# A change to a kernel

A Trainium2 kernel in raw Bass. Each change is traced through the code before it is run; then its result is given, and at the end why.

## The inputs

From the reference program:

~~~python
D_MODEL = 1024
BATCH = 1
SEQ = 256
DEPTH = 2
EPS = 1e-6
MIX_DIM = D_MODEL
CONV_DIM = MIX_DIM // 2
CONV_GROUPS = 8
CONV_K = 3
LSTM_HEADS = 4
LSTM_DIM = MIX_DIM - CONV_DIM
LSTM_DH = LSTM_DIM // LSTM_HEADS
CHUNK = 128
OFF_XIN = 0
OFF_B = OFF_XIN + CONV_DIM
OFF_C = OFF_B + CONV_DIM
OFF_Q = OFF_C + CONV_DIM
OFF_K = OFF_Q + LSTM_DIM
OFF_V = OFF_K + LSTM_DIM
OFF_O = OFF_V + LSTM_DIM
OFF_IF = OFF_O + LSTM_DIM
IN_COLS = OFF_IF + 2 * LSTM_HEADS
N_MEM = 256
X_HEADS = 4
X_DH = D_MODEL // X_HEADS
P_HEADS = 8
N_KEYS = 128
N_EXPERTS = N_KEYS * N_KEYS
P_QDIM = 256
P_HALF = P_QDIM // 2
TOPK = 16
PEER_BLOCK = 128
kernel_name = 'hybrid_conv_mlstm_peer_block'
_drawn_inputs = setup_inputs
def setup_inputs(seed: int = 0) -> dict:
    key = jax.random.key(seed)
    ks = jax.random.split(key, 24)
    def nrm(k, shape, scale):
        return jax.random.normal(k, shape, jnp.float32) * scale
    x = nrm(ks[0], (BATCH, SEQ, D_MODEL), 1.0)
    mem = nrm(ks[1], (BATCH, N_MEM, D_MODEL), 1.0)
    g_mix = 1.0 + nrm(ks[2], (DEPTH, D_MODEL), 0.02)
    w_in = nrm(ks[3], (DEPTH, D_MODEL, IN_COLS), D_MODEL ** -0.5)
    b_i = nrm(ks[4], (DEPTH, LSTM_HEADS), 0.1)
    b_f = 3.0 + nrm(ks[5], (DEPTH, LSTM_HEADS), 0.1)
    b_if = jnp.concatenate([b_i, b_f], axis=-1)
    conv_w = nrm(ks[6], (DEPTH, CONV_K, CONV_DIM), CONV_K ** -0.5)
    conv_b = nrm(ks[7], (DEPTH, CONV_DIM), 0.02)
    g_head = 1.0 + nrm(ks[8], (DEPTH, LSTM_DIM), 0.02)
    w_out = nrm(ks[9], (DEPTH, MIX_DIM, D_MODEL), MIX_DIM ** -0.5)
    g_xattn = 1.0 + nrm(ks[10], (DEPTH, D_MODEL), 0.02)
    g_mem = 1.0 + nrm(ks[11], (DEPTH, D_MODEL), 0.02)
    w_xq = nrm(ks[12], (DEPTH, D_MODEL, D_MODEL), D_MODEL ** -0.5)
    w_xk = nrm(ks[13], (DEPTH, D_MODEL, D_MODEL), D_MODEL ** -0.5)
    w_xv = nrm(ks[14], (DEPTH, D_MODEL, D_MODEL), D_MODEL ** -0.5)
    w_xo = nrm(ks[15], (DEPTH, D_MODEL, D_MODEL), D_MODEL ** -0.5)
    g_ffn = 1.0 + nrm(ks[16], (DEPTH, D_MODEL), 0.02)
    w_pq = nrm(ks[17], (DEPTH, D_MODEL, P_HEADS * P_QDIM), D_MODEL ** -0.5)
    sub_keys = nrm(ks[18], (DEPTH, P_HEADS, 2, N_KEYS, P_HALF), P_HALF ** -0.5)
    u_experts = nrm(ks[19], (DEPTH, N_EXPERTS, D_MODEL), D_MODEL ** -0.5)
    v_experts = nrm(ks[20], (DEPTH, N_EXPERTS, D_MODEL), 0.25)
    g_final = 1.0 + nrm(ks[21], (D_MODEL,), 0.02)
    return {'x': x, 'mem': mem, 'g_mix': g_mix, 'w_in': w_in, 'b_if': b_if, 'conv_w': conv_w,
            'conv_b': conv_b, 'g_head': g_head, 'w_out': w_out, 'g_xattn': g_xattn, 'g_mem': g_mem,
            'w_xq': w_xq, 'w_xk': w_xk, 'w_xv': w_xv, 'w_xo': w_xo, 'g_ffn': g_ffn, 'w_pq': w_pq,
            'sub_keys': sub_keys, 'u_experts': u_experts, 'v_experts': v_experts, 'g_final': g_final}
def setup_inputs(seed=0):
    import zlib
    import numpy as np
    out = dict(_drawn_inputs(seed))
    spreads = {}
    factors = {'g_xattn': 7.31, 'g_mem': 5.779, 'g_final': 7.542, 'g_ffn': 3.146}
    for name, (base, spread) in spreads.items():
        noise = np.random.default_rng([zlib.crc32(name.encode()), seed]).standard_normal(out[name].shape)
        drawn = base * np.exp(spread * noise) if base else spread * noise
        out[name] = __import__('jax').numpy.asarray(drawn.astype(out[name].dtype))
    for name, factor in factors.items():
        out[name] = (out[name] * factor).astype(out[name].dtype)
    return out
~~~

## The kernel

This version passes the check below. Parts that the changes do not touch are left out, as marked.

~~~python
from contextlib import ExitStack
import concourse.bass as bass
from concourse import mybir
FP32 = mybir.dt.float32
F32R = mybir.dt.float32r
BF16 = mybir.dt.bfloat16
FP16 = mybir.dt.float16
U32 = mybir.dt.uint32
ALU = mybir.AluOpType
ACT = mybir.ActivationFunctionType
AX = mybir.AxisListType
ds = bass.ds
P = 128
D = 1024
KB = D // P
T = 256
# ... lines 17 to 19 left out
EPS = 1e-6
LH = 4
LSTM_SCALE = 128 ** -0.5
XH = 4
X_SCALE = 256 ** -0.5
# ... lines 25 to 27 left out
NKEYS = 128
LOWEST = -3.4028234663852886e38
IN_SLABS, K_SLABS, OUT_SLABS, Q_SLABS, XV_SLABS, XO_SLABS, PQ_SLABS = 28, 8, 8, 8, 8, 8, 16
U_SLABS = V_SLABS = 128
# ... lines 32 to 38 left out
PQ_AT = XO_AT + XO_SLABS
U_AT = PQ_AT + PQ_SLABS
V_AT = U_AT + U_SLABS
SLABS = V_AT + V_SLABS
Z_Q, Z_K, Z_V, Z_O, Z_B, Z_U, Z_C = range(0, IN_SLABS, 4)
Z_ORDER = (12, 16, 20, 24, 0, 8, 4)
RING = 4
IN_EV, K_EV = 0, IN_SLABS
Q_EV = K_EV + K_SLABS
PQ_EV = Q_EV + Q_SLABS
U_EV = PQ_EV + PQ_SLABS
ACT_EVS = U_EV + U_SLABS
# ... lines 51 to 56 left out
N_PARAM = W_IF + KB * 8
USE_MIX, USE_MEM, USE_Y, USE_XATTN, USE_AO, USE_FFN, USES = range(7)
XN_INDEX = {USE_MIX: 0, USE_MEM: 1, USE_Y: 2, USE_XATTN: 3, USE_FFN: 4}
XN_USES = len(XN_INDEX)
PRE_MIX, PRE_FFN = 0, 1
X_PARTS = 4
SUM_MIX, SUM_MEM, SUM_OUT, SUM_XO, SUMS = 0, 3, 6, 12, 18
CHUNKED = 2 * KB
# ... lines 65 to 82 stand in the diff
    def __init__(self, eng, sem):
        self.eng, self.sem, self.n = eng, sem, 0
    def mark(self, ins):
        ins.then_inc(self.sem, 1)
        self.n += 1
    def join(self):
        self.eng.wait_ge(self.sem, self.n)
    def link(self, ins):
# ... lines 91 to 96 left out
def trunk(nc, x, mem, slabs, params, sub_keys, out):
    ctx = ExitStack()
    with ctx:
# ... lines 100 to 103 left out
        def at(name, offset, shape, dt=FP32):
            return nc.alloc_sbuf_tensor_at(name, shape, dt, offset=offset)
        def sb(name, shape, dt=FP32):
# ... lines 107 to 109 left out
            t = at(name, top[0], shape, dt)
            top[0] += (size + 31) // 32 * 32
            assert top[0] <= limit, name
            return t
        raw = sb("raw", [P, RING, D])
        w_hi = sb("w_hi", [P, RING, KB, P], F32R)
# ... lines 116 to 119 left out
        act_2 = sb("act_2", [P, 2, KB, T], F32R)
        act_hi, act_lo = act_2[:, 0], act_2[:, 1]
        y_nat = [at(f"y_nat{b}", act_at + (2 * b + 1) * RING * T * 4, [P, 2, 512]) for b in range(TB)]
        h_in = at("h_in", act_at + RING * T * 4, [P, RING, T])
        hot_col = at("hot_col", x_at, [P, 2, P, 2], FP16)
        hot_row = at("hot_row", x_at + 2048, [P, 2, PARTS, P, 2], FP16)
        h_out = at("h_out", x_at + 6144, [P, H_SLOTS, T])
        early_hi = at("early_hi", x_at, [P, EARLY, T], F32R)
# ... lines 128 to 146 left out
        gate = sb("gate", [P, NKEYS, T])
# ... lines 148 to 222 left out
        ps = ctx.enter_context(nc.psum_tensor("ps", [P, 8, 512], FP32))
# ... lines 224 to 227 left out
        raw_loaded = [sem(f"raw_loaded{j}") for j in range(RING)]
        lo_ready = [sem(f"lo_ready{j}") for j in range(RING)]
        h_stored = [sem(f"h_stored{j}") for j in range(H_SLOTS)]
        h_loaded = [sem(f"h_loaded{j}") for j in range(RING)]
        x_parked, x_back = sem("x_parked"), sem("x_back")
        hi_ready, slab_done = sem("hi_ready"), sem("slab_done")
        act_evac, dve_evac = sem("act_evac"), sem("dve_evac")
        half_out, u_half, u_sum = sem("half_out"), sem("u_half"), sem("u_sum")
# ... lines 236 to 261 left out
        gate_mm, gate_copied = sem("gate_mm"), sem("gate_copied")
# ... lines 263 to 265 left out
        def lo_count(layer, at0, g):
            return layer * (SLABS // RING) + at0 // RING + g + 1
        def settle(eng):
            eng.sem_inc(settled, 1)
        block = ctx.enter_context(nc.Block())
        @block.sync
        def _(sp):
            def load(j, slab):
                sp.dma_start(raw[:, j, :], slab).then_inc(raw_loaded[j], 16)
# ... lines 275 to 280 left out
            def next_slab(layer, at0, g, j):
                sp.wait_ge(lo_ready[j], lo_count(layer, at0, g))
                settle(sp)
                load(j, slabs[ds(layer * SLABS + at0 + g * RING + (j + RING), 1)].rearrange("o p f -> (o p) f"))
            def store_h(layer, g, j, n):
                sp.wait_ge(act_evac, layer * ACT_EVS + U_EV + RING + g * RING + (n + 1))
                settle(sp)
                sp.dma_start(h_park[ds(g * RING + n, 1)].rearrange("o p t -> (o p) t"),
                             h_out[:, j % H_SLOTS, :]).then_inc(h_stored[j % H_SLOTS], 16)
            def load_h(row, j):
                sp.dma_start(h_in[:, j, :], h_park[row].rearrange("o p t -> (o p) t")).then_inc(h_loaded[j], 16)
            for layer in range(DEPTH):
# ... lines 293 to 309 left out
                for j in range(RING):
                    next_slab(layer, U_AT, last, j)
                    store_h(layer, last, (j - H_SLOTS) % RING, j - H_SLOTS)
                    if j == 0:
                        sp.wait_ge(gate_mm, (layer + 1) * GROUPS + 1)
                        settle(sp)
                        for s in range(H_SLOTS):
                            sp.wait_ge(h_stored[s], layer * (U_SLABS // H_SLOTS * 16) + RING // H_SLOTS * 16 + 16)
# ... lines 318 to 322 left out
                for s in range(H_SLOTS):
                    sp.wait_ge(h_stored[s], (layer + 1) * (U_SLABS // H_SLOTS * 16) + 16)
                    settle(sp)
                sp.wait_ge(slab_done, layer * SLABS + V_AT)
# ... lines 327 to 337 left out
                sp.wait_ge(slab_done, layer * SLABS + V_AT + EARLY)
# ... lines 339 to 346 left out
                for j in range(RING if layer < DEPTH - 1 else 0):
                    sp.wait_ge(lo_ready[j], lo_count(layer, V_AT, V_SLABS // RING - 1))
# ... lines 349 to 354 left out
        def _(pool):
# ... lines 356 to 365 left out
            def scale(dst, count, evacs, xns):
                pool.wait_ge(xn_ready, xns)
                pool.wait_ge(act_evac, evacs)
# ... lines 369 to 371 left out
            def sum_halves(layer, at0, squares):
                pool.wait_ge(sq_ready, layer * WHOLE + squares)
                for i, n in enumerate((4, 2, 1)):
# ... lines 375 to 377 left out
                    nc.gpsimd.tensor_tensor(dst, sq[:, 0:n, :], sq[:, n:2 * n, :], ALU.add).then_inc(summed, 1)
            def sum_chunks(layer, at0, chunks):
                for n in range(1, KB - 1):
# ... lines 381 to 383 left out
                    nc.gpsimd.tensor_tensor(sq_sum[:], sq[:, 0, :] if n == 1 else sq_sum[:], sq[:, n, :],
                                            ALU.add).then_inc(summed, 1)
            for layer in range(DEPTH):
                sum_halves(layer, SUM_MIX, 1)
                pool.wait_ge(slab_done, layer * SLABS + 2)
# ... lines 389 to 392 left out
                pool.wait_ge(slab_done, layer * SLABS + XO_AT)
                pool.dma_start(skT[:], sub_keys[ds(layer, 1)].rearrange("o p s k -> (o p) s k")).then_inc(keys_loaded, 16)
# ... lines 395 to 398 left out
                pool.wait_ge(hot_row_ready, (layer + 1) * GROUPS + 1)
                settle(pool)
                pool.dma_start(par[:], params[ds(layer + 1, 1)].rearrange("o p f -> (o p) f")).then_inc(par_loaded, 16)
                pool.wait_ge(gate_copied, (layer + 1) * GROUPS + RING)
# ... lines 403 to 414 left out
                if layer < DEPTH - 1:
                    for j in (1, 2):
                        pool.wait_ge(hi_ready, (layer + 1) * SLABS + j + 1)
                        nc.gpsimd.tensor_tensor(w_lo[:, j].rearrange("p k c -> p (k c)"), raw[:, j, :],
                                                w_hi[:, j].rearrange("p k c -> p (k c)").bitcast(FP32),
                                                ALU.subtract).then_inc(lo_ready[j], 1)
        @block.scalar
        def _(act):
            step = Steps(act, act_step)
            def turn(layer, at0, g, j, evac):
                act.wait_ge(slab_done, layer * SLABS + at0 + g * RING + j + 1)
                if evac is not None:
                    evac(j, g * RING + j).then_inc(half_out, 1)
                act.wait_ge(raw_loaded[j], (layer * (SLABS // RING) + (at0 // RING + 2) + g) * 16)
                nc.scalar.activation(w_hi[:, j].rearrange("p k c -> p (k c)"), raw[:, j, :],
                                     ACT.Copy).then_inc(hi_ready, 1)
            def group(layer, at0, evac=None, slots=range(RING)):
                for j in slots:
                    turn(layer, at0, 0, j, evac)
# ... lines 434 to 439 left out
            def squares(src):
                nc.scalar.activation(sq[:], src[:], ACT.Square, scale=D ** -0.5).then_inc(sq_ready, 1)
# ... lines 442 to 444 left out
            def pre_part(k, g_col):
                nc.scalar.activation(pre_hi[:, k, :], xT[:, k, :], ACT.Copy,
                                     scale=par[:, g_col + k:g_col + k + 1]).then_inc(pre_hi_ready, 1)
            def x_group(layer, at0, ev, pre=None):
                for n in range(KB):
# ... lines 450 to 454 left out
                    nc.scalar.activation(sq[:, n, :], xT[:, n, :], ACT.Square, scale=D ** -0.5).then_inc(sq_chunk, 1)
                turn(layer, at0 + RING, 0, RING - 1, None)
            def operand_hi(layer, use, free_at=None, dst=act_hi, order=(0, 1)):
                if free_at is not None:
                    act.wait_ge(slab_done, layer * SLABS + free_at)
                for i, half in enumerate(order):
                    act.wait_ge(xn_ready, layer * (2 * XN_USES) + 2 * XN_INDEX[use] + i + 1)
                    nc.scalar.activation(dst[:, 4 * half:4 * half + 4], xn[:, 4 * half:4 * half + 4],
                                         ACT.Copy).then_inc(act_hi_ready, 1)
            act.wait_ge(consts, 4)
            nc.scalar.sem_inc(act_evac, RING)
            nc.scalar.sem_inc(gate_copied, RING)
            for s in range(H_SLOTS):
                nc.scalar.sem_inc(h_stored[s], 16)
            def first_hi(j):
                act.wait_ge(raw_loaded[j], 16)
                nc.scalar.activation(w_hi[:, j].rearrange("p k c -> p (k c)"), raw[:, j, :],
                                     ACT.Copy).then_inc(hi_ready, 1)
# ... lines 473 to 476 left out
            for layer in range(DEPTH):
# ... lines 478 to 488 left out
                nc.scalar.activation(wif_hi[:].rearrange("p k c -> p (k c)"), par[:, W_IF:W_IF + KB * 8],
                                     ACT.Copy).then_inc(wif_hi_ready, 1)
# ... lines 491 to 506 left out
                nc.scalar.activation(e_row[:], e_row[:], ACT.Exp, scale=-1.0).then_inc(e_ready, 1)
                group(layer, Z_O, copy_to(zT, Z_O), (2, 3))
                act.wait_ge(arg_ready, layer + 1)
                nc.scalar.activation(arg[:], arg[:], ACT.Exp, scale=-1.0).then_inc(dw_ready, 1)
                act.wait_ge(v_tr, layer + 1)
                nc.scalar.activation(v_nat[:].rearrange("p b h c -> p (b h c)"),
                                     ps[:, 4:6, :].rearrange("p b c -> p (b c)"), ACT.Copy).then_inc(v_nat_ready, 1)
                act.wait_ge(act_evac, layer * ACT_EVS + Z_O + 4 + RING)
# ... lines 515 to 522 left out
                nc.scalar.activation(d2[:].rearrange("p i b h -> p (i b h)"), ps[:, 6, 0:16], ACT.Square,
                                     scale=EPS ** 0.5).then_inc(d2_ready, 1)
                group(layer, Z_C, copy_to(zT, Z_C), (0, 1))
                act.wait_ge(v2_ready, layer + 1)
                nc.scalar.activation(hroot[:], d2[:, 0], ACT.Sqrt).then_inc(hroot_ready, 1)
                group(layer, Z_C, copy_to(zT, Z_C), (2, 3))
                group(layer, K1_AT, slots=(0, 1))
                operand_hi(layer, USE_Y, K1_AT, order=(1, 0))
                group(layer, K1_AT, slots=(2, 3))
# ... lines 532 to 534 left out
                group(layer, K2_AT)
                section(layer, Q_AT, Q_SLABS, copy_to(qT))
                for b in range(TB):
                    act.wait_ge(nmax_ready, layer * TB + b + 1)
                    for i in range(b * XH, (b + 1) * XH):
                        last = nc.scalar.activation(prob[:, i, :], pair(4, 8)[:, i, :], ACT.Exp, bias=nmax[:, i:i + 1],
                                                    scale=X_SCALE, accum_out=rsum[:, i:i + 1])
                    last.then_inc(exp_ready, 1)
                group(layer, XV_AT)
                act.wait_ge(pt_mm, layer + 1)
                nc.scalar.activation(probT[:, 1], pair(6, 4), ACT.Copy).then_inc(pt_act, 1)
                group(layer, XV_AT + RING, slots=(0, 1, 2))
                for half in range(2):
                    act.wait_ge(*((vmem_mm, layer + 1), (slab_done, layer * SLABS + XO_AT))[half])
                    nc.scalar.activation(v_mem[:, 1, half * 512:half * 512 + 512], ps[:, 2 + half, :],
                                         ACT.Copy).then_inc(vmem_act, 1)
                group(layer, XV_AT + RING, slots=(3,))
                for half in range(2):
                    act.wait_ge(xo_mm, layer * 2 + half + 1)
                    nc.scalar.activation(act_hi[:, 4 * half:4 * half + 4], pair(4 + 2 * half, 4),
                                         ACT.Copy).then_inc(act_hi_ready, 1)
                x_group(layer, XO_AT, OUT_SLABS, G_FFN)
                roots(layer * NORMS + NORM_FFN + 1, rstd_pre)
                group(layer, PQ_AT, copy_to(qpT))
                operand_hi(layer, USE_FFN, PQ_AT)
                section(layer, PQ_AT + RING, PQ_SLABS - RING, copy_to(qpT, RING))
                def gelu_out(at0, g, j):
                    act.wait_ge(slab_done, layer * SLABS + U_AT + at0 + g * RING + j + 1)
                    act.wait_ge(h_stored[j % H_SLOTS], (layer * (U_SLABS // H_SLOTS) + at0 // 2 + g * 2 + j // 2) * 16 + 16)
                    nc.scalar.activation(h_out[:, j % H_SLOTS:j % H_SLOTS + 1, :], ps[:, j:j + 1, 0:T],
                                         ACT.Gelu).then_inc(act_evac, 1)
# ... lines 566 to 575 stand in the diff
                                         ps[:, 4:8, :].rearrange("p b c -> p (b c)"), ACT.Copy).then_inc(sc_evac, 1)
                scores_out(0, scores0)
                act.wait_ge(x_parked, layer * 16 + 16)
                settle(act)
                act.wait_ge(act_evac, layer * ACT_EVS + U_EV + RING)
                settle(act)
                experts(0, RING)
                scores_out(1, scores1)
                experts(RING, EXP_AT - RING)
# ... lines 585 to 617 stand in the diff
                for j in range(RING):
                    gelu_out(TAIL_AT, 0, j)
                    if j < EARLY:
                        gated_hi(0, j, early_hi, early_in)
                    else:
                        gated_hi(0, j)
                with act.Fori(0, V_SLABS // RING - 1) as g:
                    for j in range(RING):
                        act.wait_ge(slab_done, layer * SLABS + V_AT + g * RING + j + 1)
                        act.wait_ge(raw_loaded[j], (layer * (SLABS // RING) + (V_AT // RING + 2) + g) * 16)
                        nc.scalar.activation(w_hi[:, j].rearrange("p k c -> p (k c)"), raw[:, j, :],
                                             ACT.Copy).then_inc(hi_ready, 1)
                        gated_hi(g + 1, j)
                def next_layers(j):
                    act.wait_ge(slab_done, layer * SLABS + SLABS - RING + j + 1)
                    act.wait_ge(raw_loaded[j], (layer + 1) * (SLABS // RING * 16) + 16)
                    nc.scalar.activation(w_hi[:, j].rearrange("p k c -> p (k c)"), raw[:, j, :],
                                         ACT.Copy).then_inc(hi_ready, 1)
                last = layer == DEPTH - 1
                def y_out(half):
                    if half == 0:
                        act.wait_ge(y_done, layer * 3 + 2)
                    else:
                        act.wait_ge(slab_done, layer * SLABS + SLABS)
                    nc.scalar.activation(y_nat[1][:, half, :], ps[:, 2 + half, :], ACT.Copy).then_inc(y_act_ready, 1)
                def of_x(m):
                    act.wait_ge(x_ffn, layer * X_PARTS + m + 1)
                    for k in (2 * m, 2 * m + 1):
                        if last:
                            nc.scalar.activation(sq[:, k, :], xT[:, k, :], ACT.Square, scale=D ** -0.5).then_inc(sq_chunk, 1)
# ... lines 648 to 668 left out
        def _(dve):
            step = Steps(dve, dve_step)
            def lo_part(layer, at0, g, j):
                dve.wait_ge(hi_ready, layer * SLABS + at0 + g * RING + j + 1)
                nc.vector.tensor_tensor(w_lo[:, j].rearrange("p k c -> p (k c)"), raw[:, j, :],
                                        w_hi[:, j].rearrange("p k c -> p (k c)").bitcast(FP32),
                                        ALU.subtract).then_inc(lo_ready[j], 1)
            def add_half(layer, dst, j, n, half):
                dve.wait_ge(half_out, layer * HALVES + half + n + 1)
                nc.vector.tensor_tensor(dst[:, ds(n, 1), :], dst[:, ds(n, 1), :], ps[:, j:j + 1, 0:T],
                                        ALU.add).then_inc(act_evac, 1)
# ... lines 680 to 683 left out
            def k_group(layer, at0, first, slots=range(RING)):
                for j in slots:
                    dve.wait_ge(slab_done, layer * SLABS + at0 + j + 1)
                    nc.vector.tensor_copy(kT[:, first + j:first + j + 1, :], ps[:, j:j + 1, 0:T]).then_inc(act_evac, 1)
                    lo_part(layer, at0 + RING, 0, j)
            def group(layer, at0, slots=range(RING)):
                for j in slots:
                    lo_part(layer, at0 + RING, 0, j)
# ... lines 692 to 695 left out
            def x_group(layer, at0, pre=None):
                for n in range(KB):
                    dve.wait_ge(slab_done, layer * SLABS + at0 + n + 1)
# ... lines 699 to 704 left out
            def section(layer, at0, slabs_n, dst, half, first=0):
                with dve.Fori(0, slabs_n // RING) as g:
                    for j in range(RING):
# ... lines 708 to 710 left out
                        nc.vector.tensor_tensor(dst[:, ds(n, 1), :], dst[:, ds(n, 1), :], ps[:, j:j + 1, 0:T],
                                                ALU.add).then_inc(act_evac, 1)
# ... lines 713 to 733 left out
            def first_lo(j):
                dve.wait_ge(hi_ready, j + 1)
                nc.vector.tensor_tensor(w_lo[:, j].rearrange("p k c -> p (k c)"), raw[:, j, :],
                                        w_hi[:, j].rearrange("p k c -> p (k c)").bitcast(FP32),
                                        ALU.subtract).then_inc(lo_ready[j], 1)
# ... lines 739 to 751 left out
            for layer in range(DEPTH):
# ... lines 753 to 777 left out
                nc.vector.tensor_tensor(e_row[:], m_row[:], ps[0:4, 5, T:2 * T], ALU.add).then_inc(eb_ready, 1)
# ... lines 779 to 806 left out
                dve.wait_ge(act_evac, layer * ACT_EVS + Z_U + 4 + RING)
# ... lines 808 to 813 left out
                nc.vector.scalar_tensor_tensor(d2[:, 0], ps[:, 7, 0:8].rearrange("p (b h) -> p b h", b=TB), 1.0 / P, d2[:, 0],
                                               ALU.mult, ALU.add).then_inc(v2_ready, 1)
# ... lines 816 to 838 left out
                dve.wait_ge(act_evac, layer * ACT_EVS + K_EV + RING)
# ... lines 840 to 858 left out
                group(layer, XV_AT)
                dve.wait_ge(pt_mm, layer + 1)
                nc.vector.tensor_copy(probT[:, 0], pair(4, 4)).then_inc(pt_dve, 1)
                group(layer, XV_AT + RING, (0, 1, 2))
                for half in range(2):
                    dve.wait_ge(*((vmem_mm, layer + 1), (slab_done, layer * SLABS + XO_AT))[half])
                    nc.vector.tensor_copy(v_mem[:, 0, half * 512:half * 512 + 512], ps[:, half, :]).then_inc(vmem_dve, 1)
                group(layer, XV_AT + RING, (3,))
# ... lines 867 to 869 left out
                for j in range(RING):
                    add_half(layer, qpT, j, j, PQ_HALF)
                    lo_part(layer, PQ_AT + RING, 0, j)
                operand_lo(layer, USE_FFN)
                section(layer, PQ_AT + RING, PQ_SLABS - RING, qpT, PQ_HALF, RING)
                due = [RING, 0.0]
                def spend(us):
                    due[1] += us
# ... lines 878 to 886 stand in the diff
                    for src, _, v, _ in rows:
                        step.mark(nc.vector.max(v[:, 0:8], src))
                    spend(2 * us)
                    step.join()
                    for src, struck, v, i in rows:
                        nc.vector.max_index(i[:, 0:8], v[:, 0:8], src)
                        step.mark(nc.vector.match_replace(struck, v[:, 0:8], src, LOWEST))
                    spend(4 * us + 0.3)
# ... lines 895 to 901 left out
                for n in range(0, TB * SETS, 2):
                    if n % SETS == 0:
                        dve.wait_ge(sc_evac, layer * TB + n // SETS + 1)
                        settle(dve)
# ... lines 906 to 912 left out
                for b in range(TB):
# ... lines 914 to 916 left out
                    for a0, na, nb in CAND:
                        shape = [P, PH, na, nb]
                        step.mark(nc.vector.tensor_tensor(
                            cand[:, :, first:first + na * nb].rearrange("p h (a b) -> p h a b", a=na),
                            tops[:, :, 0, a0:a0 + na].unsqueeze(3).to_broadcast(shape),
                            tops[:, :, 1, 0:nb].unsqueeze(2).to_broadcast(shape), ALU.add))
# ... lines 923 to 943 left out
                step.mark(nc.vector.scalar_tensor_tensor(a_f[:], by8_u[:], -2.0, by16_u[:], ALU.add, ALU.max))
                step.join()
                step.mark(nc.vector.tensor_tensor(b_at[:], b_f[:], bit_f[:], ALU.add))
                step.mark(nc.vector.scalar_tensor_tensor(a_at[:], at_f[:], float(CAND[2][0] - (N_CAND - CAND[2][1])), a_f[:],
                                                         ALU.add, ALU.max))
                spend(2.2)
                keys = top_i[:].rearrange("p (c s) a -> p c s a", s=2)
                for side, (place, found) in enumerate(((a_at, row_f), (b_at, col_f))):
# ... lines 952 to 958 left out
                    while n:
                        step.join()
                        out = found[:].rearrange("p (o c k) -> p o c k", o=1, k=TOPK) if n == 1 else pick[:, 0:n]
                        step.mark(nc.vector.tensor_tensor(out, pick[:, 0:n], pick[:, n:2 * n], ALU.add))
                        spend(0.13 * n + 0.2)
                        n //= 2
                step.join()
                dve.wait_ge(gexp_ready, layer + 1)
                step.link(nc.vector.tensor_reduce(g_sum[:], g_exp[:], AX.X, ALU.add))
                step.link(nc.vector.reciprocal(g_sum[:], g_sum[:]))
# ... lines 969 to 977 stand in the diff
                step.link(nc.vector.tensor_copy(g_parts[:, :, 0, :], g_pairs))
                step.link(nc.vector.tensor_tensor(g_parts[:, :, 1, :], g_pairs, g_parts[:, :, 0, :], ALU.subtract))
                dve.wait_ge(x_parked, layer * 16 + 16)
                def hot_rows(n):
                    dve.wait_ge(hot_row_ready, layer * GROUPS + n + 1)
                    settle(dve)
                    nc.vector.tensor_tensor(row_is[:], iota[:].unsqueeze(1).to_broadcast([P, 2, P, 2]),
                                            pick_at[:, 0, ds(n * 2, 2), :].unsqueeze(2).to_broadcast([P, 2, P, 2]),
                                            ALU.is_equal).then_inc(row_is_ready, 1)
                    dve.wait_ge(gate_mm, layer * GROUPS + n + 1)
                    dve.wait_ge(row_is_ready, layer * GROUPS + n + 1)
                    settle(dve)
                    nc.vector.tensor_tensor(hot_col[:], iota[:].unsqueeze(1).to_broadcast([P, 2, P, 2]),
                                            pick_at[:, 1, ds(n * 2, 2), :].unsqueeze(2).to_broadcast([P, 2, P, 2]),
                                            ALU.is_equal).then_inc(hot_col_ready, 1)
                    of_pick = g_parts[:, ds(n * 2, 2)].rearrange("p n i e -> p (n i) e")
                    for e in range(2):
                        last = nc.vector.tensor_tensor(
# ... lines 996 to 1021 stand in the diff
                                            ALU.subtract).then_inc(ga_ready, 1)
                for j in range(RING):
                    lo_part(layer, V_AT, 0, j)
                    if j < EARLY:
                        gated_lo(0, j, early_hi, early_lo, early_in)
                    else:
                        gated_lo(0, j)
                with dve.Fori(0, V_SLABS // RING - 1) as g:
                    for j in range(RING):
                        lo_part(layer, V_AT + RING, g, j)
# ... lines 1032 to 1036 left out
                def y_to_x(m):
                    nc.vector.tensor_tensor(xT[:, 2 * m:2 * m + 2, :], xT[:, 2 * m:2 * m + 2, :],
                                            pair(4, 8)[:, 2 * m:2 * m + 2, :], ALU.add).then_inc(x_ffn, 1)
# ... lines 1040 to 1046 left out
                if not last:
                    lo_part(layer, SLABS, 0, 0)
# ... lines 1049 to 1078 left out
        def _(pe):
            def slab_product(j, hi, lo, before=None):
# ... lines 1081 to 1086 left out
                last.then_inc(slab_done, 1)
            def wide_product(j, a, before=None):
                for k in range(KB):
                    if before is not None:
                        before(k)
                    nc.tensor.matmul(ps[:, j, :], w_hi[:, j, k, :], a[:, :, k, :], start=(k == 0), stop=False)
                    last = nc.tensor.matmul(ps[:, j, 0:T], w_lo[:, j, k, :], a[:, 0, k, :], start=False, stop=(k == KB - 1))
                last.then_inc(slab_done, 1)
            def project(layer, at0, slabs_n, evac, ev_at, ev_per_layer, wide=False):
                settle(pe)
                with pe.Fori(0, slabs_n // RING) as g:
                    for j in range(RING):
                        pe.wait_ge(lo_ready[j], lo_count(layer, at0, g))
                        pe.wait_ge(evac, layer * ev_per_layer + ev_at + g * RING + j + 1)
                        if wide:
                            wide_product(j, act_2)
                        else:
                            slab_product(j, act_hi, act_lo)
            def x_added(layer, ev_at, j):
                pe.wait_ge(dve_evac, layer * DVE_EVS + ev_at + RING + (KB - RING) + j + 1)
            def group(layer, at0, ev_at, hi=act_hi, lo=act_lo, slots=range(RING), before=None, x_at=None):
                for j in slots:
                    pe.wait_ge(lo_ready[j], lo_count(layer, at0, 0))
                    if x_at is not None:
                        x_added(layer, x_at, j)
                    pe.wait_ge(act_evac, layer * ACT_EVS + ev_at + j + 1)
                    slab_product(j, hi, lo, before if j == 0 else None)
            def wide_group(layer, at0, ev_at, a=act_2, slots=range(RING), before=None, x_at=None):
                for j in slots:
                    pe.wait_ge(lo_ready[j], lo_count(layer, at0, 0))
                    if x_at is not None:
                        x_added(layer, x_at, j)
                    pe.wait_ge(act_evac, layer * ACT_EVS + ev_at + j + 1)
                    wide_product(j, a, before if j == slots[0] else None)
# ... lines 1121 to 1128 left out
            def x_group(layer, at0, ev_at, first=0, free_at=None):
                for n in range(first, KB):
                    pe.wait_ge(lo_ready[n % RING], lo_count(layer, at0, n // RING))
                    pe.wait_ge(dve_evac, layer * DVE_EVS + ev_at + n + 1)
                    if free_at is not None and n < RING:
                        pe.wait_ge(act_evac, layer * ACT_EVS + free_at + n + 1)
# ... lines 1135 to 1144 left out
            nc.tensor.sem_inc(gate_mm, 1)
            pe.wait_ge(consts, 4)
            for layer in range(DEPTH):
# ... lines 1148 to 1155 left out
                else:
                    for half in range(2):
                        for j in range(3):
                            if half == 0:
                                pe.wait_ge(lo_ready[j], lo_count(layer, Z_Q, 0))
# ... lines 1161 to 1165 left out
                            if half == 1:
                                last.then_inc(slab_done, 1)
# ... lines 1168 to 1246 left out
                def denominators(k):
                    if k < 3 * LH // 2:
                        for i in (2 * k, 2 * k + 1):
                            h, part = i // 3, i % 3
                            at = h if part == 0 else LH + h
# ... lines 1252 to 1294 left out
                pe.wait_ge(act_evac, layer * ACT_EVS + PQ_EV + RING - 2)
# ... lines 1296 to 1298 left out
                pe.wait_ge(act_evac, layer * ACT_EVS + PQ_EV + RING)
                for b in range(TB):
                    xs_product(b, XH - 1).then_inc(xs_mm, 1)
                def memory_values(n):
                    pe.wait_ge(lo_ready[n % RING], lo_count(layer, XV_AT, n // RING))
# ... lines 1304 to 1311 left out
                    last.then_inc(slab_done, 1)
# ... lines 1313 to 1333 left out
                for half in range(2):
                    for n in range(2):
                        if half == 0:
                            pe.wait_ge(lo_ready[n], lo_count(layer, XO_AT, 0))
                            pe.wait_ge(dve_evac, layer * DVE_EVS + OUT_SLABS + n + 1)
                        pe.wait_ge(act_ready, layer * (2 * USES) + 2 * USE_AO + half + 1)
                        for k in range(4 * half, 4 * half + 4):
                            for i, (w, a) in enumerate(((w_hi, act_hi), (w_lo, act_hi), (w_hi, act_lo))):
                                last = nc.tensor.matmul(ps[:, n, 0:T], w[:, n, k, :], a[:, k, :],
                                                        start=(k == 0 and i == 0), stop=(k == KB - 1 and i == 2))
                        if half == 1:
                            last.then_inc(slab_done, 1)
# ... lines 1346 to 1350 left out
                wide_group(layer, PQ_AT, PQ_EV, pre_2, before=pre_chunk, x_at=OUT_SLABS)
                wide_group(layer, PQ_AT + RING, PQ_EV + RING, pre_2)
                operand(layer, USE_FFN)
                project(layer, PQ_AT + 2 * RING, PQ_SLABS - 2 * RING, act_evac, PQ_EV + 2 * RING, ACT_EVS, True)
                pe.wait_ge(act_evac, layer * ACT_EVS + U_EV + RING - 1)
                pe.wait_ge(keys_loaded, layer * 16 + 16)
                pe.wait_ge(scaled, layer * 2 + 2)
                def scores(b):
                    for n in range(SETS):
                        if b == 0 and n == SETS - 1:
                            pe.wait_ge(act_evac, layer * ACT_EVS + U_EV + RING)
                        last = nc.tensor.matmul(ps[:, 4 + n // 4, (n % 4) * P:(n % 4 + 1) * P],
# ... lines 1363 to 1374 stand in the diff
                        last = nc.tensor.transpose(ps[:, 4 + i // 2, (i % 2) * T + b * P:(i % 2) * T + (b + 1) * P],
# ... lines 1376 to 1396 stand in the diff
                    pe.wait_ge(ga_ready, layer * V_SLABS + g * RING + j + 1)
                    for half in range(2):
                        for b in range(TB):
                            if first:
                                pe.wait_ge(act_evac, layer * ACT_EVS + U_EV + RING + TAIL_AT + 2 * b + half + 1)
                            for i, (w, a) in enumerate(((w_hi, hi), (w_lo, hi), (w_hi, lo))):
                                last = nc.tensor.matmul(ps[:, 2 * b + half, :], a[:, j, b * P:(b + 1) * P],
                                                        w[:, j, 4 * half:4 * half + 4, :].rearrange("p k c -> p (k c)"),
# ... lines 1405 to 1407 left out
                    last.then_inc(slab_done, 1)
# ... lines 1409 to 1411 left out
                with pe.Fori(1, V_SLABS // RING - 1) as g:
# ... lines 1413 to 1415 left out
                for half in range(2):
                    for j in range(RING):
                        if half == 0:
                            pe.wait_ge(lo_ready[j], lo_count(layer, V_AT, g))
                            pe.wait_ge(ga_ready, layer * V_SLABS + g * RING + j + 1)
                        for b in range(TB):
                            for i, (w, a) in enumerate(((w_hi, act_hi), (w_lo, act_hi), (w_hi, act_lo))):
# ... lines 1423 to 1427 left out
                        if half == 1:
                            last.then_inc(slab_done, 1)
# ... lines 1430 to 1476 left out
~~~

## The check

Each version is built for the chip and then run in the instruction-level simulator with its race detector on. The run must end, and the outputs must be finite and agree with the reference within bounds. A version can fail by a data race, a semaphore race, a deadlock, NaN or inf, wrong values, a read of memory that it has not written, or a refusal by the build. The simulator fills memory that was never written with NaN and refuses most reads of bytes that still belong to an earlier tile.

## Change 1, to the kernel above

~~~diff
--- before.py
+++ after.py
@@ -65,18 +65,18 @@
 NORM_MIX, NORM_MEM, NORM_XATTN, NORM_FFN, NORMS = range(5)
 WHOLE = 2
 GROUPS = T // 4
-HOT_AT = 60
-RET_AT = 58
-EXP_AT = 48
-TAIL_AT = HOT_AT + GROUPS
-WIDE_AT = HOT_AT - 2
-WIDE = TAIL_AT - WIDE_AT
+HOT_AT = 72
+RET_AT = 70
+EXP_AT = 60
+TAIL_AT = 124
+HOT_SLABS = TAIL_AT - HOT_AT
+GROUP_AT = tuple(n * HOT_SLABS * KB // GROUPS for n in range(GROUPS))
 EARLY = RING - 1
 H_SLOTS = 2
 PARTS = 2
 GATE_SCALE = 2.0 ** 15
 TEMPS = 88
-LO_EVERY = 1.9
+LO_EVERY = 1.56
 CAND = ((0, 2, 16), (2, 6, 8), (8, 8, 1))
 N_CAND = sum(na * nb for _, na, nb in CAND)
 class Steps:
@@ -566,10 +566,23 @@
                     act.wait_ge(raw_loaded[j], (layer * (SLABS // RING) + ((U_AT + at0) // RING + 2) + g) * 16)
                     nc.scalar.activation(w_hi[:, j].rearrange("p k c -> p (k c)"), raw[:, j, :],
                                          ACT.Copy).then_inc(hi_ready, 1)
+                def half_of(at0, g, j):
+                    act.wait_ge(slab_done, layer * SLABS + U_AT + at0 + g * RING + j + 1)
+                    act.wait_ge(h_stored[j % H_SLOTS], (layer * (U_SLABS // H_SLOTS) + at0 // 2 + g * 2 + j // 2) * 16 + 16)
+                    nc.scalar.activation(h_out[:, j % H_SLOTS:j % H_SLOTS + 1, :], ps[:, j:j + 1, T:2 * T],
+                                         ACT.Copy).then_inc(u_half, 1)
+                    act.wait_ge(raw_loaded[j], (layer * (SLABS // RING) + ((U_AT + at0) // RING + 2) + g) * 16)
+                    nc.scalar.activation(w_hi[:, j].rearrange("p k c -> p (k c)"), raw[:, j, :],
+                                         ACT.Copy).then_inc(hi_ready, 1)
+                def gelu_of(at0, g, j):
+                    slot = h_out[:, j % H_SLOTS:j % H_SLOTS + 1, :]
+                    act.wait_ge(u_sum, layer * TAIL_AT + at0 + g * RING + j + 1)
+                    nc.scalar.activation(slot, slot, ACT.Gelu).then_inc(act_evac, 1)
                 def experts(at0, slabs_n):
                     with act.Fori(0, slabs_n // RING) as g:
                         for j in range(RING):
-                            gelu_out(at0, g, j)
+                            half_of(at0, g, j)
+                            gelu_of(at0, g, j)
                 def scores_out(b, dst):
                     act.wait_ge(sc_mm, layer * TB + b + 1)
                     nc.scalar.activation(dst[:].rearrange("p n k -> p (n k)"),
@@ -585,33 +598,25 @@
                 act.wait_ge(fin_ready, layer + 1)
                 nc.scalar.activation(g_exp[:], g_exp[:], ACT.Exp).then_inc(gexp_ready, 1)
                 experts(EXP_AT, HOT_AT - RING - EXP_AT)
-                def half_of(at0, g, j):
-                    act.wait_ge(slab_done, layer * SLABS + U_AT + at0 + g * RING + j + 1)
-                    act.wait_ge(h_stored[j % H_SLOTS], (layer * (U_SLABS // H_SLOTS) + at0 // 2 + g * 2 + j // 2) * 16 + 16)
-                    nc.scalar.activation(h_out[:, j % H_SLOTS:j % H_SLOTS + 1, :], ps[:, j:j + 1, T:2 * T],
-                                         ACT.Copy).then_inc(u_half, 1)
-                    act.wait_ge(raw_loaded[j], (layer * (SLABS // RING) + ((U_AT + at0) // RING + 2) + g) * 16)
-                    nc.scalar.activation(w_hi[:, j].rearrange("p k c -> p (k c)"), raw[:, j, :],
-                                         ACT.Copy).then_inc(hi_ready, 1)
-                def gelu_of(at0, g, j):
-                    slot = h_out[:, j % H_SLOTS:j % H_SLOTS + 1, :]
-                    act.wait_ge(u_sum, layer * WIDE + at0 - WIDE_AT + g * RING + j + 1)
-                    nc.scalar.activation(slot, slot, ACT.Gelu).then_inc(act_evac, 1)
-                for j in range(RING - 2):
-                    gelu_out(HOT_AT - RING, 0, j)
-                half_of(HOT_AT - RING, 0, RING - 2)
-                gelu_of(HOT_AT - RING, 0, RING - 2)
-                with act.Fori(0, GROUPS // RING) as g:
-                    for s in range(RING):
-                        half_of(HOT_AT - (0 if s else RING), g, (s - 1) % RING)
-                        act.wait_ge(gate_mm, layer * GROUPS + g * RING + s + 2)
-                        settle(act)
-                        nc.scalar.activation(gate[:, :, ds(g * (4 * RING) + 4 * s, 4)],
-                                             ps[:, 4 + s, :].rearrange("p (t i) -> p i t", t=4),
-                                             ACT.Copy, scale=1.0 / GATE_SCALE).then_inc(gate_copied, 1)
-                        gelu_of(HOT_AT - (0 if s else RING), g, (s - 1) % RING)
-                half_of(TAIL_AT - RING, 0, RING - 1)
-                gelu_of(TAIL_AT - RING, 0, RING - 1)
+                for j in range(RING - 1):
+                    half_of(HOT_AT - RING, 0, j)
+                    gelu_of(HOT_AT - RING, 0, j)
+                def gate_out(n):
+                    act.wait_ge(gate_mm, layer * GROUPS + n + 2)
+                    nc.scalar.activation(gate[:, :, 4 * n:4 * n + 4],
+                                         ps[:, 4 + n % RING, :].rearrange("p (t i) -> p i t", t=4),
+                                         ACT.Copy, scale=1.0 / GATE_SCALE).then_inc(gate_copied, 1)
+                n = 0
+                for m in range(-1, HOT_SLABS):
+                    while n < GROUPS and GROUP_AT[n] + 1.3 < KB * (m + 1):
+                        gate_out(n)
+                        n += 1
+                    half_of(HOT_AT + m // RING * RING, 0, m % RING)
+                    while n < GROUPS and GROUP_AT[n] + 1.3 < KB * (m + 1) + 4.2:
+                        gate_out(n)
+                        n += 1
+                    gelu_of(HOT_AT + m // RING * RING, 0, m % RING)
+                assert n == GROUPS
                 def gated_hi(g, j, hi=act_hi, h=h_in):
                     act.wait_ge(gated_ready, layer * V_SLABS + g * RING + j + 1)
                     nc.scalar.activation(hi[:, j:j + 1, :], h[:, j:j + 1, :], ACT.Copy).then_inc(ga_hi_ready, 1)
@@ -878,9 +883,14 @@
                     while due[1] >= LO_EVERY and due[0] < HOT_AT:
                         due[1] -= LO_EVERY
                         next_lo()
+                def add_u(n):
+                    slot = h_out[:, n % H_SLOTS:n % H_SLOTS + 1, :]
+                    dve.wait_ge(u_half, layer * TAIL_AT + n + 1)
+                    nc.vector.tensor_tensor(slot, slot, ps[:, n % RING:n % RING + 1, 0:T], ALU.add).then_inc(u_sum, 1)
                 def next_lo():
                     n = due[0]
                     due[0] += 1
+                    add_u(n - RING)
                     lo_part(layer, U_AT + n // RING * RING, 0, n % RING)
                 def top16(first, second, us):
                     rows = (first, second)
@@ -969,9 +979,8 @@
                 nc.vector.scalar_tensor_tensor(g_exp[:], g_exp[:], GATE_SCALE,
                                                g_sum[:].unsqueeze(2).to_broadcast([P, TB * PH, TOPK]),
                                                ALU.mult, ALU.mult).then_inc(decoded, 1)
-                while due[0] < HOT_AT:
+                while due[0] < HOT_AT + 1:
                     next_lo()
-                lo_part(layer, U_AT + HOT_AT, 0, 0)
                 dve.wait_ge(ret_mm, layer + 1)
                 step.mark(nc.vector.tensor_copy(pick_at[:].rearrange("p i n e -> p (i n e)"), ps[:, 4, :]))
                 g_pairs = ps[:, 5, 0:T].rearrange("p (n e) -> p n e", e=2)
@@ -996,26 +1005,17 @@
                             hot_row[:, e], row_is[:, e:e + 1].to_broadcast([P, PARTS, P, 2]),
                             of_pick[:, PARTS * e:PARTS * e + PARTS].unsqueeze(2).to_broadcast([P, PARTS, P, 2]), ALU.mult)
                     last.then_inc(hot_row_ready, 1)
-                def add_u(n, j):
-                    slot = h_out[:, j % H_SLOTS:j % H_SLOTS + 1, :]
-                    dve.wait_ge(u_half, layer * WIDE + n + (HOT_AT - WIDE_AT + j + 1))
-                    nc.vector.tensor_tensor(slot, slot, ps[:, j % RING:j % RING + 1, 0:T], ALU.add).then_inc(u_sum, 1)
-                def turn(g, j, more=True):
-                    add_u(g * RING, j - 2)
-                    lo_part(layer, U_AT + HOT_AT + (j + 2) // RING * RING, g, (j + 2) % RING)
-                    if more:
-                        hot_rows(g * RING + (j + 1))
                 hot_rows(0)
-                lo_part(layer, U_AT + HOT_AT, 0, 1)
-                with dve.Fori(0, GROUPS // RING - 1) as g:
-                    for j in range(RING):
-                        turn(g, j)
-                for j in range(RING):
-                    turn(GROUPS // RING - 1, j, j < RING - 1)
-                for j in (2, 3):
-                    add_u(GROUPS - RING, j)
-                for j in (2, 3):
-                    lo_part(layer, U_AT + TAIL_AT, 0, j)
+                next_lo()
+                n = 1
+                for m in range(HOT_SLABS):
+                    while n < GROUPS and GROUP_AT[n] < KB * (m + 1):
+                        hot_rows(n)
+                        n += 1
+                    next_lo()
+                assert n == GROUPS
+                for m in (2, 1):
+                    add_u(TAIL_AT - m)
                 def gated_lo(g, j, hi=act_hi, lo=act_lo, h=h_in):
                     dve.wait_ge(ga_hi_ready, layer * V_SLABS + g * RING + j + 1)
                     nc.vector.tensor_tensor(lo[:, j:j + 1, :], h[:, j:j + 1, :], hi[:, j:j + 1, :].bitcast(FP32),
@@ -1363,12 +1363,12 @@
                                                 qpT[:, n, b * P:(b + 1) * P], skT[:, n, :], start=True, stop=True)
                     last.then_inc(sc_mm, 1)
                 scores(0)
-                project(layer, U_AT, RING, act_evac, U_EV, ACT_EVS)
+                project(layer, U_AT, RING, act_evac, U_EV, ACT_EVS, True)
                 pe.wait_ge(sc_evac, layer * TB + 1)
                 scores(1)
-                project(layer, U_AT + RING, RET_AT // RING * RING - RING, act_evac, U_EV + RING, ACT_EVS)
+                project(layer, U_AT + RING, RET_AT // RING * RING - RING, act_evac, U_EV + RING, ACT_EVS, True)
                 at = RET_AT // RING * RING
-                group(layer, U_AT + at, U_EV + at, slots=range(RET_AT % RING))
+                wide_group(layer, U_AT + at, U_EV + at, slots=range(RET_AT % RING))
                 pe.wait_ge(decoded, layer + 1)
                 for i, src in enumerate((row_f[:], col_f[:], g_exp[:].rearrange("p c k -> p (c k)"))):
                     for b in range(TB):
@@ -1376,21 +1376,22 @@
                                                    src[:, b * P:(b + 1) * P], ident[:])
                 last.then_inc(ret_mm, 1)
                 wide_group(layer, U_AT + at, U_EV + at, slots=range(RET_AT % RING, RING))
-                def gates_of(n, s):
+                def gates_of(n):
                     pe.wait_ge(gate_copied, layer * GROUPS + n + 1)
                     pe.wait_ge(hot_col_ready, layer * GROUPS + n + 1)
                     pe.wait_ge(hot_row_ready, layer * GROUPS + n + 2)
                     for i in range(4):
                         for part in range(PARTS):
-                            last = nc.tensor.matmul(ps[:, 4 + s, i * P:(i + 1) * P], hot_col[:, i // 2, :, i % 2],
+                            last = nc.tensor.matmul(ps[:, 4 + n % RING, i * P:(i + 1) * P], hot_col[:, i // 2, :, i % 2],
                                                     hot_row[:, i // 2, part, :, i % 2], start=(part == 0), stop=(part == PARTS - 1))
                     last.then_inc(gate_mm, 1)
-                with pe.Fori(0, GROUPS // RING) as g:
-                    for j in range(RING):
-                        gates_of(g * RING + j, j)
-                        pe.wait_ge(lo_ready[j], lo_count(layer, U_AT + HOT_AT, g))
-                        pe.wait_ge(act_evac, layer * ACT_EVS + (U_EV + HOT_AT) + g * RING + j + 1)
-                        wide_product(j, act_2)
+                for m in range(HOT_SLABS):
+                    def groups_before(k):
+                        if KB * m + k in GROUP_AT:
+                            gates_of(GROUP_AT.index(KB * m + k))
+                    pe.wait_ge(lo_ready[m % RING], lo_count(layer, U_AT + HOT_AT, m // RING))
+                    pe.wait_ge(act_evac, layer * ACT_EVS + (U_EV + HOT_AT) + m + 1)
+                    wide_product(m % RING, act_2, groups_before)
                 group(layer, U_AT + TAIL_AT, U_EV + TAIL_AT)
                 def expert_out(g, j, first=False, final=False, hi=act_hi, lo=act_lo):
                     pe.wait_ge(lo_ready[j], lo_count(layer, V_AT, g))
~~~

### Trace

1. The hunks, in diff order.
 - Constants: HOT_AT 60→72, RET_AT 58→70, EXP_AT 48→60, TAIL_AT 124 (same value). HOT_SLABS = 52. GROUP_AT has 64 entries n*416//64 = 0, 6, 13, 19, 26 ... 409. LO_EVERY 1.9→1.56.
 - ACT: half_of and gelu_of move up; `experts` uses them for every slab (h_out, ps banks 0-3 columns T:2T, u_half, u_sum, act_evac, hi_ready).
 - ACT hot part: unrolled, with gate_out(n) reading banks 4-7 and writing gate, gate_copied.
 - DVE: add_u(n) moves up and next_lo calls it (h_out, ps 0:T, u_half, u_sum, lo_ready).
 - DVE: the drain runs to HOT_AT + 1; the separate lo_part of slab 72 goes.
 - DVE hot part: unrolled hot_rows and next_lo; two trailing add_u; the trailing lo_part pair goes.
 - PE: U slabs 0-57 become wide products; the hot part puts gates_of inside wide_product through `before`.

2. Constants. The ACT list is experts(0, 4) = slabs 0-3, experts(4, 56) = 4-59, experts(60, 8) = 60-67, then j = 0..2 = 68-70. With m = -1, `m // RING * RING` is -4 and `m % RING` is 3, so slab 71. With m = 0..51 the slabs are 72-123. gelu_out then takes 124-127. Every U slab is evacuated once.

3. PE wide products. Each fills a 512-column bank: hi and lo activations with w_hi, then w_lo on columns 0:T. ACT copies T:2T and DVE adds 0:T, so the sum holds all three terms. act_2 was already the operand of the wide PQ project, and `operand(layer, USE_FFN)` precedes that. `group` at TAIL_AT stays narrow and gelu_out reads 0:T. Consistent.

4. Bank reuse. PE writes bank j for slab n after act_evac reaches U_EV + n + 1. With the initial RING increments this is the gelu of slab n-4. That gelu waits u_sum for n-4, and u_sum follows both the ACT copy (u_half) and the DVE add. No read is left open when PE writes.

5. The h_out slot: half_of(n) waits h_stored. DVE waits u_half n+1 before the in-place add; ACT waits u_sum n+1 before the in-place Gelu. The per-layer base is TAIL_AT = 124, so 124 adds per layer are needed. All three accesses are chained.

6. Hot part, does the interleave stall? First trips: PE slab 72 needs lo 72 (drain, n = 72) and gelu 68 (add_u(68) in the same next_lo). Group 0 sits at k = 0 and group 1 at k = 6. DVE hot_rows(1) waits gate_mm for group 0, then next_lo n = 74 gives add_u(70). ACT with m = -1 copies slab 71, runs gate_out(0) since 1.3 < 4.2, then waits for add_u(71), which DVE does at m = 1 after hot_rows(2). That one waits only for group 1, in slab 72. Middle trip m: slab 72+m needs lo 72+m from DVE trip m-2 and gelu 68+m, also fed by trip m-2. Those trips need only groups of slabs up to m-2. ACT before that gelu has gates with GROUP_AT + 1.3 < 8(m-3) + 4.2, inside slab m-3 at the latest. No cycle. Last: 409 < 416 on DVE, and 410.3 < 416 on ACT, so both asserts hold.

7. Gate banks. Group n writes bank 4 + n % 4 after gate_copied n+1, meaning gate_out(n-4) has completed. gate_out(n) waits gate_mm n+2 including the initial one. Columns 4n:4n+4 are disjoint per n. Closed by `act.wait_ge(gate_mm, layer * GROUPS + n + 2)`.

8. The early part. The gelu of slab 59 now needs add_u(59), which is in next_lo n = 63. ACT reaches it before `act.wait_ge(fin_ready, layer + 1)`, and DVE waits for gexp_ready before its drain loop. So 60 next_lo calls, about 93.6 of spent time, must occur first. Formerly slab 47 needed 44 calls at 1.9, about 83.6. Several spend arguments are left out, so this sum cannot be formed. The same holds for scores_out(1), which now waits on the adds of slabs 0-3.

9. Does DVE produce every low part? due[0] starts at RING = 4; U slabs 0-3 come from the preceding section. `while due[0] < HOT_AT + 1` ends after n = 72, with due[0] = 73. The lone `next_lo()` after hot_rows(0) does n = 73. The loop over 52 trips does n = 74 at m = 0, n = 100 at m = 26 and n = 125 at m = 51. Its last add_u is 121. Then `for m in (2, 1): add_u(TAIL_AT - m)` adds 122 and 123, making 124 adds, as step 5 needs. That line contains no lo_part.

10. Slabs 126 and 127 then? The removed code had `for j in (2, 3): lo_part(layer, U_AT + TAIL_AT, 0, j)`, exactly those two. Old count for comparison: HOT_AT+0, +1, then 64 turns for +2..+65, up to 125, then 126 and 127. The new sequence also ends at 125 and lacks that pair. The next DVE lo_part calls are `lo_part(layer, V_AT, 0, j)`, for V slabs.

11. Could another engine supply lo_ready[2] and [3]? Printed Pool increments are for the next layer's slabs 1 and 2, after its hi_ready. Some Pool lines are left out, but they are unchanged, and lo_count is one per slab per slot. The former code had DVE supply 126 and 127 itself, so a hidden extra supply would have put the passing counts one ahead.

12. Follow it. PE runs `group(layer, U_AT + TAIL_AT, ...)`: slabs 124 and 125 proceed. For j = 2 it waits `lo_ready[2] >= lo_count(layer, U_AT + TAIL_AT, 0)`, short by one. ACT does gelu_out(TAIL_AT, 0, 0) and 1, then at j = 2 waits slab_done for U_AT + 127, which PE never gives. DVE does lo_part(V_AT, 0, 0) and at most lo_part(V_AT, 0, 1), with gated_lo for j = 0 and 1 if gated work arrives. It then needs hi_ready at V_AT + 3, whose ACTIVATE stands behind ACT's blocked wait. SP waits in next_slab for the same lo_ready[2]. DVE's next lo_ready[2] increment lies behind its own hi_ready wait: PE waits on DVE, DVE on ACT, ACT on PE.

13. Weighing. If the budget in step 8 falls short, it gives an earlier hang, but it is unproved. The missing pair in steps 9-12 hangs layer 0 on every schedule, before any output is written. The printed hot-part data accesses are chained by semaphores, so no race is found ahead of it. The forecast is a deadlock at U slab 126, with PE waiting on lo_ready[2].

Verdict before the run: it deadlocks (chance of passing: 4 in 100).

### Result

The version deadlocked.

~~~text
DeadlockException: Deadlock detected!
simulate(): machine quiescent with 9 timeline(s) still parked — deadlock:
  Core 0: PL waits for SP, SP waits for PL.
  The program has branches, so an instruction said to be still to come may never run.
  Core 0: PL is stuck at I-913 (EventSemaphore, just before kernel.py:407): h_loaded3 (Sem113) is 0 and must be >= 16. SP I-358 (DMACopy, kernel.py:291) would add 16, but comes 15 instructions after I-335, where SP is stuck; 5 more instructions would add to it.
  Core 0: SP is stuck at I-335 (EventSemaphore, just before kernel.py:274): lo_ready2 (Sem106) is 52 and must be >= 53. PL I-973 (TensorTensor, kernel.py:418) would add 1, but comes 20 instructions after I-913, where PL is stuck; 52 more instructions would add to it.
  Core 0: PE is stuck at I-11828 (EventSemaphore, just before kernel.py:1085): lo_ready2 (Sem106) is 52 and must be >= 53. PL I-973 (TensorTensor, kernel.py:418) would add 1, but comes 20 instructions after I-913, where PL is stuck; 52 more instructions would add to it.
  Core 0: ACT is stuck at I-2346 (EventSemaphore, just before kernel.py:564): slab_done (Sem117) is 210 and must be >= 211. PE I-11852 (Matmult, kernel.py:1085) would add 1, but comes 24 instructions after I-11828, where PE is stuck; 169 more instructions would add to it.
  Core 0: DVE is stuck at I-5832 (TensorTenso
~~~

## Trying a fix

Step 10 found it: PE and SP, parked on lo_ready2 at 52 of 53, lack the low part of U slab 126; ACT's slab_done 211 is that slab's. The message is cut at DVE. The two closing add_u calls need their lo_part, for 126 and 127.

~~~diff
--- before.py
+++ after.py
@@ -1015,6 +1015,6 @@
                     next_lo()
                 assert n == GROUPS
-                for m in (2, 1):
-                    add_u(TAIL_AT - m)
+                for m in range(2):
+                    next_lo()
                 def gated_lo(g, j, hi=act_hi, lo=act_lo, h=h_in):
                     dve.wait_ge(ga_hi_ready, layer * V_SLABS + g * RING + j + 1)
~~~

With due[0] at 126, two next_lo calls give add_u(122), lo 126, add_u(123), lo 127: still 124 adds, and U slabs complete. ACT raises hi_ready for 126 in half_of(122) and for 127 in half_of(123), each before the gelu_of there, so DVE's new order closes no cycle. What the hang hid remains open: the expert output, layer 1, and the values. The dropped settle(act) is a small risk. Chance of passing: 84 in 100.

The patched version passed the check.

The run confirms that the two `next_lo` calls end the hang and that both layers then finish within bounds, so dropping `settle(act)` did no harm in the simulator; the patched version was not run on a chip. The patch cures the fault: it supplies the missing low parts and still gives 124 adds. It adds no wait beyond each slab's own, and of what the change removed it restores only the two low parts.

## Why change 1 failed

The deciding rule comes from the code: each slab needs one increment of its own slot's `lo_ready`, and `lo_count` counts on it. Before the change the separate `lo_part` pair after the loop gave it for the last two U slabs. The SP and Pool cycle that the message names first is a consequence. A chip would hang too, since the increment is absent from the program (not run).

The trace in hindsight. The forecast was right. Steps 9 and 10 decided it, and step 12 followed it to the wait on `lo_ready[2]`. The doubt in step 8, a `spend` budget resting on left-out arguments, is settled in the simulator: the patched version keeps those lines and ends, and the failing run got past them to slab 126. Step 11 leaned on unchanged, left-out Pool lines; the count of 52 bears it out.

To carry over. When a loop that supplies one semaphore increment per slab is replaced by a counter-driven helper, list the first and last index it produces and check that what the removed tail calls supplied beyond it is still supplied, in whatever form. Count each semaphore of the tail separately, here `u_sum` complete while `lo_ready` was two slabs short.
